# A change to a kernel

A Trainium2 kernel in raw Bass. Each change is traced through the code before it is run; then its result is given, and at the end why.

## The inputs

From the reference program:

~~~python
D_MODEL = 2048
BATCH = 1
SEQ = 256
DEPTH = 1
N_META = 16
BLOCK_Q = 128
D_MIX = D_MODEL
D_ATTN = D_MIX // 2
D_CONV = D_MIX - D_ATTN
ATTN_HEAD_DIM = 128
N_ATTN_HEADS = D_ATTN // ATTN_HEAD_DIM
CONV_GROUP_DIM = 128
N_CONV_GROUPS = D_CONV // CONV_GROUP_DIM
GROUP_DIM = 128
N_GROUPS = D_MIX // GROUP_DIM
CONV_WIDTH = 3
D_FF = -(-8 * D_MODEL // (3 * 256)) * 256
D_IN = 3 * D_ATTN + 3 * D_CONV + N_ATTN_HEADS
EPS = 1e-6
NEG = -1e30
HEAD_DIM = 128
ATTN_WIDTH = D_MODEL // 2
ATTN_HEADS = ATTN_WIDTH // HEAD_DIM
POOL_WIDTH = D_MODEL // 2
POOL_WINDOWS = (2, 4, 8, 16)
POOL_GROUPS = len(POOL_WINDOWS)
POOL_GROUP_WIDTH = POOL_WIDTH // POOL_GROUPS
DILATED_PATTERNS = ((128, 1), (512, 4), (2048, 16))
SUB_BLOCK = 128
D_FF_2 = 4 * D_MODEL
ROPE_THETA = 10000.0
LN_EPS = 1e-5
DEEPNORM_ALPHA = (2.0 * DEPTH) ** 0.25
DEEPNORM_BETA = (8.0 * DEPTH) ** -0.25
IN_WIDTH = 3 * ATTN_WIDTH + POOL_WIDTH + 2 * D_MODEL
_drawn_inputs = setup_inputs
def setup_inputs(seed=0):
    out = dict(first_inputs(seed))
    for name, value in second_inputs(seed + 1).items():
        if name != "x":
            out[name + "_2"] = value
    return out
def setup_inputs(seed=0):
    import zlib
    import numpy as np
    out = dict(_drawn_inputs(seed))
    spreads = {}
    factors = {'out_gain': 3.715,
     'norm_ffn': 5.068,
     'final_norm': 2.877,
     'pool_scale_2': 4.137,
     'ln_mix_b_2': 2.691,
     'ln_ff_b_2': 2.769}
    for name, (base, spread) in spreads.items():
        noise = np.random.default_rng([zlib.crc32(name.encode()), seed]).standard_normal(out[name].shape)
        drawn = base * np.exp(spread * noise) if base else spread * noise
        out[name] = __import__('jax').numpy.asarray(drawn.astype(out[name].dtype))
    for name, factor in factors.items():
        out[name] = (out[name] * factor).astype(out[name].dtype)
    return out
~~~

## The kernel

This version passes the check below. Parts that the changes do not touch are left out, as marked.

~~~python
from contextlib import ExitStack
import numpy as np
import concourse.bass as bass
from concourse import mybir
F32 = mybir.dt.float32
F32R = mybir.dt.float32r
I32 = mybir.dt.int32
ALU = mybir.AluOpType
ACT = mybir.ActivationFunctionType
AX_X = mybir.AxisListType.X
P = 128
D = 2048
KT = D // P
SEQ = 256
META = 16
TOK = META + SEQ
HEADS = 8
D_FF1 = 5632
D_FF2 = 8192
NEG = -1e30
RMS_EPS = 1e-6
LN_EPS = 1e-5
ALPHA = 2.0 ** 0.25
SCALE = float(P) ** -0.5
UNIT_K = 2
BLOCK = 4
UNIT = UNIT_K * BLOCK * P
RAW = 5
SPLIT = 4
OUT_BANKS = 6
HEAD_STEPS = 16
CONV_TOK = SEQ + 2
POOL_WINDOWS = (2, 4, 8, 16)
# ... lines 34 to 38 left out
REAL = slice(META, TOK)
PARAMS = {}
# ... lines 41 to 46 left out
N_PARAMS = _at
C_IDENT, C_FREQ, C_SIGN, C_RAMP = 0, P, P + 1, P + 2
N_CONST = C_RAMP + 4 * 16
class Tile:
    def __init__(self, n, stage, j, block):
        self.n, self.stage, self.j, self.block, self.tau = n, stage, j, block, None
class Block:
    def __init__(self, stage, weight, keys, units, operand, cols, kts, tail, group):
        self.stage, self.weight, self.units, self.operand, self.cols = stage, weight, units, operand, cols
        self.kts, self.tail, self.group, self.tiles = kts, tail, group, [Tile(None, stage, j, self) for j in keys]
class Plan:
    def __init__(self):
        self.blocks, self.stream, self.steps, self.first_step = [], [], [], {}
        self.tiles, self.finish, self.first_tile, self.last_tile = [], {}, {}, {}
# ... lines 61 to 83 left out
        for step in range(len(self.steps)):
# ... lines 85 to 122 left out
    for part in range(2):
# ... lines 124 to 143 left out
    def __init__(self, eng):
        self.e, self.passed = eng, {}
    def wait_ge(self, sem, value):
        if value > self.passed.get(id(sem), 0):
            self.e.wait_ge(sem, value)
            self.passed[id(sem)] = value
def two_blocks(nc, w, tokens, params, consts, mask1, mask2, positions, out):
# ... lines 151 to 154 left out
    with ExitStack() as ctx:
        def sb(name, shape, dt=F32):
            return ctx.enter_context(nc.sbuf_tensor(name, shape, dt))
        def sem(name):
            return ctx.enter_context(nc.semaphore(name))
# ... lines 160 to 175 left out
        ones = sb("ones", [P, P])
        row = sb("row", [P, TOK])
        shift = sb("shift", [P, SEQ])
        turn_tab = sb("turn_tab", [P, 2 * SEQ])
        cosr, sinr = turn_tab[:, 0:SEQ], turn_tab[:, SEQ:2 * SEQ]
        acc = sb("acc", [P, TOK])
        acc2 = sb("acc2", [P, SEQ])
# ... lines 183 to 186 left out
        work = [sb(f"work{i}", [P, TOK]) for i in range(8)]
        tiny = sb("tiny", [P, 3, 16])
        soft = sb("soft", [P, 2, 3, 2])
        ln_tiny = sb("ln_tiny", [P, 6, 4])
        ident = con[:, C_IDENT:C_IDENT + P]
        square_buf = (acc2, shift)
        out_bank = [ctx.enter_context(nc.psum_tensor(f"out_bank{i}", [P, 512], F32)) for i in range(OUT_BANKS)]
        side_bank = [ctx.enter_context(nc.psum_tensor(f"side_bank{i}", [P, 512], F32)) for i in range(2)]
        def bank_of(t):
            return out_bank[t.n % OUT_BANKS]
        def freed(t):
            return t.n + 1 - N_KEY_TILES
        def p_col(name, i):
            c = PARAMS[name] + i
            return par[:, c:c + 1]
# ... lines 202 to 223 left out
        rms_summed, rms_step, rms_spread, row_ready = (sem("rms_summed"), sem("rms_step"), sem("rms_spread"),
                                                       sem("row_ready"))
# ... lines 226 to 243 left out
        attn_gated, pool_gated, merged = sem("attn_gated"), sem("pool_gated"), sem("merged")
        ln_first, ln_centred, ln_squared, ln_summed = (sem("ln_first"), sem("ln_centred"), sem("ln_squared"),
                                                       sem("ln_summed"))
        ln_mean, ln_shift, ln_total, ln_step, ln_spread, ln_row, ln_warm = (
            sem("ln_mean"), sem("ln_shift"), sem("ln_total"), sem("ln_step"), sem("ln_spread"), sem("ln_row"),
            sem("ln_warm"))
        res_scaled, res_shifted, res_done = sem("res_scaled"), sem("res_shifted"), sem("res_done")
        ff_cols, ff_step, ff_squared = sem("ff_cols"), sem("ff_step"), sem("ff_squared")
        out_scaled_v, out_scaled_g, out_shifted_v, out_shifted_g, out_ready = (
            sem("out_scaled_v"), sem("out_scaled_g"), sem("out_shifted_v"), sem("out_shifted_g"), sem("out_ready"))
        last_step = {u: step for step, (_, units, _) in enumerate(steps) for u in units}
        block_of = {u: blk for blk in plan.blocks for u in blk.units}
        split_unit = [u for u in range(len(plan.stream)) if block_of[u].stage != "pool"]
        split_no = {u: m for m, u in enumerate(split_unit)}
        unit_reads = {}
        for blk in plan.blocks:
# ... lines 260 to 262 left out
        def unit_free(u):
            if u in unit_reads:
                return unit_read, unit_reads[u]
            return tile_done, block_of[u].tiles[-1].n + 1
# ... lines 267 to 274 left out
        def stage_tiles(*stages):
            return [t for t in plan.tiles if t.stage in stages]
# ... lines 277 to 279 left out
        N_KEY_TILES = first_tile["q", 0].n
# ... lines 281 to 297 left out
        def head_at(step, first):
            hd, rest = divmod(step - first, HEAD_STEPS)
            return hd if rest == 0 and 0 <= hd < HEADS else None
        def tiles_at(step, part, *stages):
            for t in finish.get(step - max(0, part - 1), ()):
                if t.stage in stages and t.stage != "pool":
                    yield t
# ... lines 305 to 322 left out
        FORGET = Q0 + 18
        SQUARE0 = 18
        RMS_AT = [(Q0, 2), (last_tile["out", 0].tau + 11, 3), (last_tile["down", 3].tau + 11, 3)]
        RMS_STARTS = [(0, P, TOK - P), (META, META + P), (META, META + P)]
        RMS_FROM = [0, META, META]
        rms_base = [0, 10, 19]
        LN_TILES = [stage_tiles("out2"), [t for t in stage_tiles("ff2") if t.block.group == 3]]
        LN_MEAN_AT = [tiles[3].tau + 9 for tiles in LN_TILES]
        LN_ROWS_AT = [(LN_TILES[0][15].tau + 8, 4), (LN_TILES[1][15].tau + 2, 1)]
        OUT0 = LN_ROWS_AT[1][0] + 5
        def centre_step(l, j):
            return LN_TILES[l][3].tau + 14 + 3 * j if j < 4 else LN_TILES[l][j].tau
        centre_at = [{}, {}]
        for l in range(2):
            for j in range(KT):
                centre_at[l].setdefault(centre_step(l, j), []).append(j)
        out_step = [OUT0 + j + (9 if j % 3 == 1 else 3) for j in range(KT)]
        out_order = sorted(range(KT), key=lambda j: (out_step[j], j))
        out_no = {j: i for i, j in enumerate(out_order)}
        END = OUT0 + KT + 8
        side_of, side_release = {}, []
        def sync_program(eng):
            s = Lane(eng)
            loaded = [0]
            def load_unit():
                m = loaded[0]
                weight, b, u = plan.stream[m]
                if m >= RAW:
                    old = m - RAW
                    if old in split_no:
                        s.wait_ge(lo_split, split_no[old] + 1)
                    else:
                        s.wait_ge(tile_done, block_of[old].tiles[-1].n + 1)
                s.e.dma_start(raw[:, m % RAW, :], w[weight][b, u]).then_inc(raw_landed[m % RAW], 16)
                loaded[0] += 1
            def load_tokens(i):
                s.e.dma_start(h[:, 2 * i:2 * i + 2, :], tokens[:, 2 * i:2 * i + 2, :]).then_inc(tokens_landed[i], 16)
            half = UNIT // 2
            weight, b, u = plan.stream[0]
            s.e.dma_start(raw[:, 0, 0:half], w[weight][b, u, :, 0:half]).then_inc(first_landed, 16)
            s.e.dma_start(raw[:, 0, half:UNIT], w[weight][b, u, :, half:UNIT]).then_inc(raw_landed[0], 16)
            loaded[0] = 1
            load_unit()
            load_tokens(1)
            load_unit()
            load_tokens(2)
            load_unit()
            load_unit()
            for i in range(3, KT // 2):
                load_tokens(i)
            s.e.dma_start(con[:, :], consts).then_inc(consts_landed, 16)
            s.e.dma_start(masks[:, 0:sum(KEYS1)], mask1).then_inc(masks_landed, 16)
            gu_units = [u for blk in plan.blocks if blk.stage == "gu" for u in blk.units]
            k2_units = [u for blk in plan.blocks if blk.stage == "k2" for u in blk.units]
            while loaded[0] < len(plan.stream):
                if loaded[0] == gu_units[14]:
                    s.wait_ge(rms_spread, 2)
                    s.e.dma_start(work[6][:, 0:SEQ].bitcast(I32), positions).then_inc(positions_landed, 16)
                if loaded[0] == k2_units[6]:
                    s.wait_ge(y_attn, HEADS)
                    s.e.dma_start(masks[:, :], mask2).then_inc(masks_landed, 16)
                load_unit()
            for i in range(KT // 2):
                s.wait_ge(out_ready, max(out_no[2 * i], out_no[2 * i + 1]) + 1)
                s.e.dma_start(out[:, 2 * i:2 * i + 2, :], h[:, 2 * i:2 * i + 2, REAL]).then_inc(outputs_stored, 16)
            s.wait_ge(outputs_stored, 16 * (KT // 2))
        def tensor_program(eng):
            t_ = Lane(eng)
            def take_side(kind, key, sem_free, value):
                i = len(side_release)
                if i >= 2:
                    t_.wait_ge(*side_release[i - 2])
                side_release.append((sem_free, value))
                side_of[kind, key] = side_bank[i % 2]
                return side_bank[i % 2]
            def wait_operand(blk, kt):
# ... lines 399 to 401 left out
                elif stage == "out":
                    t_.wait_ge(y1_split, max(y1_no[x] for x in range(kt + 1)) + 1)
                elif stage == "gu":
                    t_.wait_ge(norm_split, kt + 1)
# ... lines 406 to 420 left out
            def moving(blk, cols, kt):
                if blk.operand == "a":
                    lo, hi = {"all": (0, TOK), "pair": (META, TOK), "conv": (META - 2, TOK)}[cols]
                    return a_op[:, kt, 0, lo:hi], a_op[:, kt, 1, lo:hi], a_op[:, kt, :, lo:hi]
                hi = SEQ + 2 if cols == "affine" else SEQ
                return b_op[:, kt, 0, 0:hi], b_op[:, kt, 1, 0:hi], b_op[:, kt, :, 0:hi]
            def wait_bank(tile):
                if tile.n >= OUT_BANKS:
                    old = plan.tiles[tile.n - OUT_BANKS]
                    if old.n < N_KEY_TILES:
                        t_.wait_ge(k_copied, old.n + 1)
                    else:
                        t_.wait_ge(bank_free, freed(old))
# ... lines 434 to 449 left out
            def forget_product(blk):
                tile, slot = blk.tiles[0], split_no[blk.units[0]] % SPLIT
                to = bank_of(tile)[0:32 + HEADS, 0:TOK]
                t_.wait_ge(lo_split, split_no[blk.units[0]] + 1)
                wait_bank(tile)
                for kt in range(KT):
                    both = w_hi[:, slot, 64 * kt:64 * kt + 32 + HEADS]
                    t_.e.matmul(to, both, a_op[:, kt, 0, :], start=kt == 0, stop=False, skip_group_check=True)
                    mm = t_.e.matmul(to, both, a_op[:, kt, 1, :], start=False, stop=kt == KT - 1, skip_group_check=True)
                mm.then_inc(tile_done)
# ... lines 460 to 596 left out
            def second_mixer(step):
# ... lines 598 to 617 left out
                if (hd := head_at(step, U0 + 25)) is not None:
# ... lines 619 to 624 left out
                    t_.e.matmul(bank[:, P:SEQ], v[:, 1, hs], probs_t[:, SEQ:3 * P], start=False, stop=True,
                                skip_group_check=True).then_inc(attended2)
            def layer_norm(step):
                for l in range(2):
                    if step == LN_MEAN_AT[l]:
                        bank = take_side("ln_mean", l, ln_shift, l + 1)
                        t_.wait_ge(ln_first, 2 * l + 1)
                        t_.wait_ge(ln_summed, 31 * l + 3)
                        t_.e.matmul(bank[:, 0:SEQ], ones[:, :], acc[:, REAL], start=True, stop=True).then_inc(ln_mean)
                    at, gap = LN_ROWS_AT[l]
                    if step == at:
                        bank = take_side("ln_total", l, ln_step, 14 * l + 1)
                        t_.wait_ge(ln_summed, 31 * l + 31)
                        t_.wait_ge(ln_centred, KT * (l + 1))
                        t_.wait_ge(ln_squared, KT * (l + 1))
                        for i in range(2):
                            s = META + i * P
# ... lines 642 to 644 left out
                        for i in range(2):
                            t_.e.matmul(bank[:, 2 + i:3 + i], acc2[:, i * P:(i + 1) * P], ones[:, 0:1],
                                        start=True, stop=False)
                            mm = t_.e.matmul(bank[:, 2 + i:3 + i], last[:, i * P:(i + 1) * P], ones[:, 0:1],
                                             start=False, stop=True)
                        mm.then_inc(ln_total)
                    if step == at + 4 * gap:
                        b1 = take_side("ln_row", l, row_ready, 4 + l)
# ... lines 653 to 657 left out
                        b2 = take_side("ln_shift", l, ln_row, l + 1)
                        t_.wait_ge(ln_step, 14 * l + 14)
                        for i in range(2):
                            mm = t_.e.matmul(b2[:, i * P:(i + 1) * P], ones[:, :], work[5][:, i * P:(i + 1) * P],
                                             start=True, stop=True)
                        mm.then_inc(ln_spread)
            for step in range(END):
                if step < n_steps:
                    blk, units, x = steps[step]
                    if blk.stage == "pool":
                        pool_step(units)
                    elif blk.stage == "f":
                        forget_product(blk)
# ... lines 671 to 679 left out
        def scalar_program(eng):
            a = Lane(eng)
            def split_hi(m):
                u = split_unit[m]
                a.wait_ge(raw_landed[u % RAW], 16 * (u // RAW + 1))
                if m >= SPLIT:
                    a.wait_ge(*unit_free(split_unit[m - SPLIT]))
                a.e.copy(w_hi[:, m % SPLIT, :], raw[:, u % RAW, :]).then_inc(hi_split)
            def first_operand(kt):
                a.wait_ge(tokens_landed[kt // 2], 16)
                a.wait_ge(params_landed, 16)
                a.e.activation(a_op[:, kt, 0, :], h[:, kt, :], ACT.Copy, scale=p_col("norm_mix", kt)).then_inc(in1_hi)
            def first_square(kt):
                a.wait_ge(tokens_landed[kt // 2], 16)
                if kt == 0:
                    a.e.activation(acc[:, :], h[:, 0, :], ACT.Square).then_inc(square1_act)
                else:
                    if kt > 2:
                        a.wait_ge(square1_added, kt - 2)
                    a.e.activation(work[6 + (kt - 1) % 2][:, :], h[:, kt, :], ACT.Square).then_inc(square1_act)
            def copy_half(tile, y):
                a.wait_ge(tile_done, tile.n + 1)
                a.e.copy(y, bank_of(tile)[:, SEQ:2 * SEQ]).then_inc(half_copied)
# ... lines 703 to 824 left out
            def second_mixer(step):
# ... lines 826 to 843 left out
                for tile in tiles_at(step, 2, "gate"):
# ... lines 845 to 848 left out
                    if i == 16:
                        a.wait_ge(merged, 8)
                    a.e.activation(ytile[:, i % KT, :], work[i % 2][:, 0:SEQ], ACT.Sigmoid).then_inc(gate_ready)
                for tile in tiles_at(step, 1, "k2", "q2"):
# ... lines 853 to 859 left out
                for tile in tiles_at(step, 3, "bp"):
                    if tile.j >= 8:
                        a.wait_ge(merged, tile.j + 1)
                        a.e.copy(a_op[:, tile.j, 0, REAL], work[4 + tile.j % 4][:, 0:SEQ]).then_inc(merged_hi)
                if 0 <= step - BR2 < 8:
                    j = step - BR2
                    a.wait_ge(merged, j + 1)
                    a.wait_ge(tile_done, last_tile["gate", 1].n + 1)
                    a.e.copy(a_op[:, j, 0, REAL], q[:, j, :]).then_inc(merged_hi)
            def layer_norm(step):
                for l in range(2):
                    if step == LN_MEAN_AT[l]:
                        a.wait_ge(ln_mean, l + 1)
                        if l == 1:
                            a.wait_ge(res_shifted, KT)
                            a.wait_ge(ff_split, D_FF2 // P)
                        a.e.activation(shift[:, :], side_of["ln_mean", l][:, 0:SEQ], ACT.Copy,
                                       scale=4.0 / D).then_inc(ln_shift)
                    for j in centre_at[l].get(step - 1, ()) if step else ():
                        if j > 0:
                            ln_square(l, j)
                    for j in centre_at[l].get(step, ()):
                        if j == 0:
                            ln_square(l, j)
                    at, gap = LN_ROWS_AT[l]
                    if step == at:
                        a.wait_ge(set_up, 1)
                        a.e.activation(ln_tiny[:, 4, 0:1], ones[:, 0:1], ACT.Sqrt).then_inc(ln_warm)
                    if step == at + gap:
                        a.wait_ge(ln_step, 14 * l + 4)
                        a.e.activation(ln_tiny[:, 1, 0:2], ln_tiny[:, 2, 0:2], ACT.Sqrt).then_inc(ln_step)
                    if step == at + 4 * gap:
                        a.wait_ge(ln_spread, 2 * l + 1)
                        a.wait_ge(gate_scaled, len(gate_no))
                        if l == 1:
                            a.wait_ge(ff_split, D_FF2 // P)
                            a.wait_ge(res_scaled, KT)
                        a.e.copy(row[:, REAL], side_of["ln_row", l][:, 0:SEQ]).then_inc(row_ready)
            def ln_square(l, j):
                hr = h[:, j, REAL]
                a.wait_ge(ln_centred, KT * l + j + 1)
                if j == 0:
                    a.e.activation(acc2[:, :], hr, ACT.Square).then_inc(ln_squared)
                else:
                    if j >= 4:
                        a.wait_ge(ln_summed, 31 * l + 3 + 2 * (j - 3))
                    a.e.activation(work[j % 3][:, 0:SEQ], hr, ACT.Square).then_inc(ln_squared)
                if l == 0:
                    a.wait_ge(tile_done, last_tile["bp", 3].n + 1)
                    a.e.activation(b_op[:, j, 0, 0:SEQ], hr, ACT.Copy, scale=p_col("ln_mix_g", j)).then_inc(ln_hi)
            def second_ffn(step):
                for tile in tiles_at(step, 3, "ff1"):
                    g, slot = tile.block.group, tile.j
                    a.wait_ge(ff_squared, ff_base[g] + slot + 1)
                    a.wait_ge(tile_done, (last_tile["ff2", g - 1] if g else last_tile["out2", 0]).n + 1)
                    a.e.copy(a_op[:, slot, 0, REAL], work[slot % 4][:, 0:SEQ]).then_inc(ff_hi)
                j, rest = divmod(step - (FF0 + 39), 5)
                if rest == 0 and 0 <= j < KT:
                    a.wait_ge(res_shifted, j + 1)
                    a.e.activation(h[:, j, REAL], h[:, j, REAL], ACT.Identity, scale=p_col("ln_mix_g", j),
                                   bias=p_col("ln_mix_b", j)).then_inc(res_done)
                for j in range(KT):
                    if step == out_step[j]:
                        if j % 3 == 1:
                            a.wait_ge(out_shifted_g, j // 3 + 1)
                        else:
                            a.wait_ge(out_shifted_v, j - (j + 1) // 3 + 1)
                        a.e.activation(h[:, j, REAL], h[:, j, REAL], ACT.Identity, scale=p_col("ln_ff_g", j),
                                       bias=p_col("ln_ff_b", j)).then_inc(out_ready)
            def halves(step):
                for tile in finish.get(step, ()):
                    if tile.stage == "pool":
                        a.wait_ge(tile_done, tile.n + 1)
                        a.e.activation(b_op[:, 8 + tile.j, 0, 0:SEQ], bank_of(tile)[:, 0:SEQ], ACT.Copy,
                                       scale=p_col("pool_scale", tile.j)).then_inc(pooled_hi)
                    if tile.stage == "k":
                        a.wait_ge(tile_done, tile.n + 1)
# ... lines 937 to 1033 left out
        def vector_program(eng):
            v_ = Lane(eng)
            def split_lo(m):
                u = split_unit[m]
                v_.wait_ge(hi_split, m + 1)
                if u == f_unit:
                    high = w_hi[:, m % SPLIT, :].rearrange("p (k c) -> p k c", c=64)[:, :, 32:32 + HEADS]
                    whole = raw[:, u % RAW, :].rearrange("p (k c) -> p k c", c=64)[:, :, 32:32 + HEADS]
                    v_.e.tensor_tensor(high, whole, high.bitcast(F32), ALU.subtract).then_inc(lo_split)
                    return
                v_.e.tensor_tensor(w_lo[:, m % SPLIT, :], raw[:, u % RAW, :], w_hi[:, m % SPLIT, :].bitcast(F32),
                                   ALU.subtract).then_inc(lo_split)
            def first_operand(kt):
                v_.wait_ge(in1_hi, kt + 1)
                v_.e.scalar_tensor_tensor(a_op[:, kt, 1, :], h[:, kt, :], p_col("norm_mix", kt),
                                          a_op[:, kt, 0, :].bitcast(F32), ALU.mult, ALU.subtract).then_inc(in1_split)
            def add_square(kt):
                v_.wait_ge(square1_act, kt + 1)
                if kt > 1:
                    v_.wait_ge(square1_added, kt - 1)
                v_.e.tensor_tensor(acc[:, :], acc[:, :], work[6 + (kt - 1) % 2][:, :], ALU.add).then_inc(square1_added)
            def join(tile, y):
                v_.wait_ge(half_copied, joined_no[tile.n] + 1)
                v_.e.tensor_tensor(y, y, bank_of(tile)[:, 0:SEQ], ALU.add).then_inc(bank_free)
            def into_h(tile, first_scale=None):
                hr, bank, i = h[:, tile.j, REAL], bank_of(tile), added_no[tile.n]
                v_.wait_ge(tile_done, tile.n + 1)
                if first_scale is None:
                    v_.e.tensor_tensor(hr, hr, bank[:, 0:SEQ], ALU.add).then_inc(half_added)
                else:
                    v_.e.scalar_tensor_tensor(hr, hr, first_scale, bank[:, 0:SEQ], ALU.mult, ALU.add).then_inc(half_added)
                v_.wait_ge(half_added, i + 1)
                v_.e.tensor_tensor(hr, hr, bank[:, SEQ:2 * SEQ], ALU.add).then_inc(bank_free)
            def polish(ms, y, z, sem_, value):
                v_.wait_ge(sem_, value)
                v_.e.tensor_tensor(z, y, y, ALU.mult).then_inc(sem_)
                v_.wait_ge(sem_, value + 1)
                v_.e.tensor_tensor(z, z, ms, ALU.mult).then_inc(sem_)
                v_.wait_ge(sem_, value + 2)
                v_.e.tensor_scalar(z, z, -0.5, 1.5, ALU.mult, ALU.add).then_inc(sem_)
                v_.wait_ge(sem_, value + 3)
                v_.e.tensor_tensor(y, y, z, ALU.mult).then_inc(sem_)
# ... lines 1076 to 1211 left out
            def convolution(step):
                for tile in tiles_at(step, 3, "conv"):
                    what, j = tile.j
                    if what == "h":
                        y, u = work[2 + j % 2], work[j % 2][:, 0:SEQ]
                        v_.wait_ge(gated_c, j + 1)
                        v_.e.tensor_scalar(u, y[:, 0:SEQ], p_col("conv_w", j), None, ALU.mult).then_inc(conv_done)
                        for tap in (1, 2):
                            v_.wait_ge(conv_done, 3 * j + tap)
                            v_.e.scalar_tensor_tensor(u, y[:, tap:tap + SEQ], p_col("conv_w", 8 * tap + j), u,
                                                      ALU.mult, ALU.add).then_inc(conv_done)
# ... lines 1223 to 1237 left out
            def norm_operand(step):
                for r, stage, group, gain in ((1, "out", 0, "norm_ffn"), (2, "down", 3, "final_norm")):
                    for tile in tiles_at(step, 2, stage):
                        if tile.block.group == group:
                            j = tile.j
                            v_.wait_ge(norm_hi, KT * (r - 1) + j + 1)
                            v_.e.scalar_tensor_tensor(a_op[:, j, 1, REAL], h[:, j, REAL], p_col(gain, j),
                                                      a_op[:, j, 0, REAL].bitcast(F32), ALU.mult,
                                                      ALU.subtract).then_inc(norm_split)
# ... lines 1247 to 1391 left out
            def split_merged(j, src):
                v_.wait_ge(merged_hi, j + 1)
                v_.e.tensor_tensor(a_op[:, j, 1, REAL], src, a_op[:, j, 0, REAL].bitcast(F32),
                                   ALU.subtract).then_inc(merged_split)
            def centre(l, j):
                hr = h[:, j, REAL]
                v_.wait_ge(ln_shift, l + 1)
                v_.wait_ge(bank_free, freed(LN_TILES[l][j]))
                v_.e.tensor_tensor(hr, hr, shift[:, :], ALU.subtract).then_inc(ln_centred)
                if j == 0:
                    v_.wait_ge(ln_centred, KT * l + 1)
                    v_.e.tensor_copy(acc[:, REAL], hr).then_inc(ln_first)
            def layer_norm(step):
                for l in range(2):
# ... lines 1406 to 1412 left out
                        centre(l, j)
                    if step == LN_TILES[l][0].tau:
                        if l == 0:
                            v_.wait_ge(rms_summed, 3)
                        v_.wait_ge(bank_free, freed(LN_TILES[l][0]))
                        v_.e.tensor_copy(acc[:, REAL], h[:, 0, REAL]).then_inc(ln_first)
                    at, gap = LN_ROWS_AT[l]
                    y, z, o, m2 = (ln_tiny[:, i, 0:2] for i in (1, 2, 3, 0))
                    means = ln_tiny[:, 5, 0:4]
                    base = 14 * l
                    if step == at + gap:
                        v_.wait_ge(ln_total, l + 1)
                        v_.e.tensor_scalar(means, side_of["ln_total", l][:, 0:4], 1.0 / D, None,
                                           ALU.mult).then_inc(ln_step)
                        v_.wait_ge(ln_step, base + 1)
                        v_.e.tensor_tensor(z, means[:, 0:2], means[:, 0:2], ALU.mult).then_inc(ln_step)
                        v_.wait_ge(ln_step, base + 2)
                        v_.e.scalar_tensor_tensor(m2, means[:, 2:4], LN_EPS, z, ALU.add, ALU.subtract).then_inc(ln_step)
                        v_.wait_ge(ln_step, base + 3)
                        v_.e.reciprocal(z, m2).then_inc(ln_step)
                    if step == at + 3 * gap:
                        polish(m2, y, z, ln_step, base + 5)
                        v_.wait_ge(ln_step, base + 9)
                        v_.wait_ge(merged, KT)
                        for i in range(2):
                            v_.e.tensor_scalar(work[4][:, i * P:(i + 1) * P], ident, y[:, i:i + 1], None,
# ... lines 1439 to 1444 left out
                    if step == at + 4 * gap:
                        v_.wait_ge(ln_spread, 2 * l + 2)
                        v_.e.tensor_copy(shift[:, :], side_of["ln_shift", l][:, 0:SEQ]).then_inc(ln_row)
            def split_centred(j):
                v_.wait_ge(ln_hi, j + 1)
                v_.e.scalar_tensor_tensor(b_op[:, j, 1, 0:SEQ], h[:, j, REAL], p_col("ln_mix_g", j),
                                          b_op[:, j, 0, 0:SEQ].bitcast(F32), ALU.mult, ALU.subtract).then_inc(ln_split)
            def second_ffn(step):
                for tile in tiles_at(step, 4, "ff1"):
                    g, slot = tile.block.group, tile.j
                    v_.wait_ge(ff_hi, ff_base[g] + slot + 1)
                    v_.e.tensor_tensor(a_op[:, slot, 1, REAL], work[slot % 4][:, 0:SEQ],
                                       a_op[:, slot, 0, REAL].bitcast(F32), ALU.subtract).then_inc(ff_split)
                for tile in tiles_at(step, 1, "ff1"):
                    i = ff_base[tile.block.group] + tile.j
                    s = work[tile.j % 4]
                    y = s[:, 0:SEQ]
                    v_.wait_ge(ln_row, 1)
                    v_.wait_ge(ff_cols, i + 1)
                    v_.wait_ge(bank_free, freed(tile))
                    v_.e.scalar_tensor_tensor(y, shift[:, :], s[:, SEQ:SEQ + 1], y, ALU.mult, ALU.add).then_inc(ff_step)
                    v_.wait_ge(ff_step, 2 * i + 1)
                    v_.e.tensor_scalar(y, y, s[:, SEQ + 1:SEQ + 2], 0.0, ALU.add, ALU.max).then_inc(ff_step)
                for first, sem_, at in ((FF0 + 36, res_scaled, 0), (FF0 + 37, res_shifted, 1)):
                    j, rest = divmod(step - first, 5)
                    if rest == 0 and 0 <= j < KT:
                        hr = h[:, j, REAL]
                        if at == 0:
                            v_.wait_ge(row_ready, 4)
                            v_.wait_ge(ln_hi, KT)
                            v_.wait_ge(ln_total, 1)
                            v_.wait_ge(ln_split, KT)
                            v_.e.tensor_tensor(hr, hr, row[:, REAL], ALU.mult).then_inc(sem_)
                        else:
                            v_.wait_ge(res_scaled, j + 1)
                            v_.wait_ge(ln_row, 1)
                            v_.e.tensor_tensor(hr, hr, shift[:, :], ALU.add).then_inc(sem_)
                for j in range(KT):
                    if j % 3 != 1:
                        i = j - (j + 1) // 3
                        hr = h[:, j, REAL]
                        if step == OUT0 + j:
                            v_.wait_ge(row_ready, 5)
                            v_.wait_ge(ln_total, 2)
                            v_.wait_ge(ln_squared, 2 * KT)
                            v_.e.tensor_tensor(hr, hr, row[:, REAL], ALU.mult).then_inc(out_scaled_v)
                        if step == OUT0 + j + 1:
                            v_.wait_ge(out_scaled_v, i + 1)
                            v_.wait_ge(ln_row, 2)
                            v_.e.tensor_tensor(hr, hr, shift[:, :], ALU.add).then_inc(out_shifted_v)
            def evict(step):
                for tile in finish.get(step, ()):
                    if tile.stage == "pool":
                        j = tile.j
                        v_.wait_ge(pooled_hi, j + 1)
                        v_.e.scalar_tensor_tensor(b_op[:, 8 + j, 1, 0:SEQ], bank_of(tile)[:, 0:SEQ],
                                                  p_col("pool_scale", j), b_op[:, 8 + j, 0, 0:SEQ].bitcast(F32),
                                                  ALU.mult, ALU.subtract).then_inc(bank_free)
                    elif tile.stage == "q":
                        join(tile, work[tile.j % 4][:, 0:SEQ])
                    elif tile.stage == "gu":
                        join(tile, work[2 * (tile.j[1] % 2) + (tile.j[0] == "up")][:, 0:SEQ])
                    elif tile.stage in ("k2", "q2"):
                        join(tile, work[rope_no[tile.n] % 4][:, 0:SEQ])
                    elif tile.stage == "v2":
                        join(tile, work[tile.j % 4][:, 0:SEQ])
                    elif tile.stage == "u":
                        join(tile, work[tile.j % 2][:, 0:SEQ])
                    elif tile.stage == "gate":
                        join(tile, work[gate_no[tile.n] % 2][:, 0:SEQ])
                    elif tile.stage == "ba":
                        join(tile, work[tile.j % 4][:, 0:SEQ])
                    elif tile.stage == "bp":
                        join(tile, work[4 + tile.j % 4][:, 0:SEQ])
                    elif tile.stage == "out":
                        into_h(tile)
                    elif tile.stage == "down":
                        into_h(tile)
                    elif tile.stage == "out2":
                        v_.wait_ge(h_normed, tile.j + 1)
                        into_h(tile, ALPHA)
                    elif tile.stage == "ff2":
                        if tile.block.group == 0:
                            v_.wait_ge(res_done, tile.j + 1)
                        into_h(tile, ALPHA if tile.block.group == 0 else None)
                    elif tile.stage == "ff1":
                        s = work[tile.j % 4]
                        bank = bank_of(tile)
                        i = ff_base[tile.block.group] + tile.j
                        v_.wait_ge(tile_done, tile.n + 1)
                        if i < 4:
                            v_.wait_ge(ln_total, 1)
                        v_.wait_ge(row_ready, 4)
                        v_.e.tensor_copy(s[:, SEQ:SEQ + 2], bank[:, SEQ:SEQ + 2]).then_inc(ff_cols)
                        v_.wait_ge(ff_cols, i + 1)
                        v_.e.tensor_tensor(s[:, 0:SEQ], bank[:, 0:SEQ], row[:, REAL], ALU.mult).then_inc(bank_free)
# ... lines 1541 to 1578 left out
        def pool_program(eng):
# ... lines 1580 to 1598 left out
            def h_squares(step):
                for r, stage, group in ((1, "out", 0), (2, "down", 3)):
                    for tile in tiles_at(step, 2, stage):
                        if tile.block.group == group and tile.j > 0:
                            j = tile.j
                            g.wait_ge(h_squared, KT * (r - 1) + j + 1)
                            if j > 1:
                                g.wait_ge(h_summed, (KT - 1) * (r - 1) + j - 1)
                            g.e.tensor_tensor(acc[:, REAL], acc[:, REAL], square_buf[j % 2][:, :],
                                              ALU.add).then_inc(h_summed)
            def second_mixer(step):
# ... lines 1610 to 1622 left out
                for tile in tiles_at(step, 1, "u"):
# ... lines 1624 to 1635 left out
                    while span < win:
# ... lines 1637 to 1642 left out
                        g.e.tensor_tensor(o[:, lo:TOK], src[:, lo:TOK], src[:, lo - span:TOK - span],
                                          ALU.add).then_inc(u_added)
                        src, span, n = o, 2 * span, n + 1
                for tile in tiles_at(step, 1, "ba"):
# ... lines 1647 to 1652 left out
                for tile in tiles_at(step, 2, "bp"):
# ... lines 1654 to 1658 left out
                    if j < 8:
                        g.wait_ge(scored2, HEADS)
                    g.e.tensor_tensor(q[:, j, :] if j < 8 else y, y, ytile[:, sig, :], ALU.add).then_inc(merged)
            def layer_norm(step):
                for l in range(2):
                    for tile in tiles_at(step, 1, "out2" if l == 0 else "ff2"):
                        j = tile.j
                        if (l == 0 or tile.block.group == 3) and 1 <= j < 4:
                            g.wait_ge(bank_free, freed(tile))
                            g.wait_ge(ln_first, 2 * l + 1)
                            if j > 1:
                                g.wait_ge(ln_summed, 31 * l + j - 1)
                            g.e.tensor_tensor(acc[:, REAL], acc[:, REAL], h[:, j, REAL], ALU.add).then_inc(ln_summed)
                    for j in centre_at[l].get(step - 1, ()):
                        if 1 <= j < KT - 1:
                            n = 31 * l + 3 + 2 * (j - 1)
                            g.wait_ge(ln_first, 2 * l + 2)
                            g.wait_ge(ln_centred, KT * l + j + 1)
                            g.wait_ge(ln_summed, n)
                            g.e.tensor_tensor(acc[:, REAL], acc[:, REAL], h[:, j, REAL], ALU.add).then_inc(ln_summed)
                            g.wait_ge(ln_squared, KT * l + j + 1)
                            g.e.tensor_tensor(acc2[:, :], acc2[:, :], work[j % 3][:, 0:SEQ], ALU.add).then_inc(ln_summed)
            def second_ffn(step):
                for tile in tiles_at(step, 1, "ff1"):
                    i = ff_base[tile.block.group] + tile.j
                    y = work[tile.j % 4][:, 0:SEQ]
                    g.wait_ge(ff_step, 2 * i + 2)
                    g.e.tensor_tensor(y, y, y, ALU.mult).then_inc(ff_squared)
                for j in range(1, KT, 3):
                    hr = h[:, j, REAL]
                    if step == OUT0 + j:
                        g.wait_ge(row_ready, 5)
                        g.wait_ge(ln_total, 2)
                        g.wait_ge(ln_squared, 2 * KT)
                        g.e.tensor_tensor(hr, hr, row[:, REAL], ALU.mult).then_inc(out_scaled_g)
                    if step == OUT0 + j + 3:
                        g.wait_ge(out_scaled_g, j // 3 + 1)
                        g.wait_ge(ln_row, 2)
                        g.e.tensor_tensor(hr, hr, shift[:, :], ALU.add).then_inc(out_shifted_g)
            g.e.memset(ones[:, :], 1.0).then_inc(set_up)
            g.e.memset(probs[:, :, :], 0.0).then_inc(set_up)
            for step in range(END):
                convolution(step)
                h_squares(step)
                second_mixer(step)
# ... lines 1704 to 1711 left out
def pack_weight(m, tiles=None):
    rows, cols = m.shape
    m = m.reshape(rows // (UNIT_K * P), UNIT_K, P, cols // P, P)
    if tiles is not None:
        m = m[:, :, :, tiles, :]
    m = m.reshape(rows // (UNIT_K * P), UNIT_K, P, cols // (BLOCK * P), BLOCK * P)
    m = m.transpose(3, 0, 2, 1, 4)
    return np.ascontiguousarray(m).reshape(m.shape[0], m.shape[1], P, UNIT)
def feature_columns(vec):
    return vec.reshape(-1, P).T
# ... lines 1722 to 1741 left out
def kernel(**inputs):
# ... lines 1743 to 1777 left out
    def put(name, cols):
        params[0:cols.shape[0], PARAMS[name]:PARAMS[name] + cols.shape[1]] = cols
# ... lines 1780 to 1797 left out
    aps = {n: nc.dram_tensor(n, x.shape, mybir.dt.from_np(x.dtype), kind="ExternalInput").ap()
           for n, x in arrays.items()}
    out = nc.dram_tensor("out", (P, KT, SEQ), F32, kind="ExternalOutput").ap()
# ... lines 1801 to 1806 left out
~~~

## The check

Each version is built for the chip and then run in the instruction-level simulator with its race detector on. The run must end, and the outputs must be finite and agree with the reference within bounds. A version can fail by a data race, a semaphore race, a deadlock, NaN or inf, wrong values, a read of memory that it has not written, or a refusal by the build. The simulator fills memory that was never written with NaN and refuses most reads of bytes that still belong to an earlier tile.

## Change 1, to the kernel above

~~~diff
--- before.py
+++ after.py
@@ -249,8 +249,8 @@
             sem("ln_warm"))
         res_scaled, res_shifted, res_done = sem("res_scaled"), sem("res_shifted"), sem("res_done")
         ff_cols, ff_step, ff_squared = sem("ff_cols"), sem("ff_step"), sem("ff_squared")
-        out_scaled_v, out_scaled_g, out_shifted_v, out_shifted_g, out_ready = (
-            sem("out_scaled_v"), sem("out_scaled_g"), sem("out_shifted_v"), sem("out_shifted_g"), sem("out_ready"))
+        eps_added, end_mean, end_step = sem("eps_added"), sem("end_mean"), sem("end_step")
+        end_centred, end_scaled, out_ready = sem("end_centred"), sem("end_scaled"), sem("out_ready")
         last_step = {u: step for step, (_, units, _) in enumerate(steps) for u in units}
         block_of = {u: blk for blk in plan.blocks for u in blk.units}
         split_unit = [u for u in range(len(plan.stream)) if block_of[u].stage != "pool"]
@@ -328,18 +328,16 @@
         rms_base = [0, 10, 19]
         LN_TILES = [stage_tiles("out2"), [t for t in stage_tiles("ff2") if t.block.group == 3]]
         LN_MEAN_AT = [tiles[3].tau + 9 for tiles in LN_TILES]
-        LN_ROWS_AT = [(LN_TILES[0][15].tau + 8, 4), (LN_TILES[1][15].tau + 2, 1)]
-        OUT0 = LN_ROWS_AT[1][0] + 5
+        LN_ROWS_AT = [(LN_TILES[0][15].tau + 8, 4)]
+        LAST = LN_TILES[1][15].tau
+        PIECES = ((0, 4), (4, 8), (8, 12), (12, 14), (14, 16))
         def centre_step(l, j):
             return LN_TILES[l][3].tau + 14 + 3 * j if j < 4 else LN_TILES[l][j].tau
         centre_at = [{}, {}]
         for l in range(2):
             for j in range(KT):
                 centre_at[l].setdefault(centre_step(l, j), []).append(j)
-        out_step = [OUT0 + j + (9 if j % 3 == 1 else 3) for j in range(KT)]
-        out_order = sorted(range(KT), key=lambda j: (out_step[j], j))
-        out_no = {j: i for i, j in enumerate(out_order)}
-        END = OUT0 + KT + 8
+        END = LAST + 6
         side_of, side_release = {}, []
         def sync_program(eng):
             s = Lane(eng)
@@ -383,7 +381,7 @@
                     s.e.dma_start(masks[:, :], mask2).then_inc(masks_landed, 16)
                 load_unit()
             for i in range(KT // 2):
-                s.wait_ge(out_ready, max(out_no[2 * i], out_no[2 * i + 1]) + 1)
+                s.wait_ge(out_ready, 2 * i + 2)
                 s.e.dma_start(out[:, 2 * i:2 * i + 2, :], h[:, 2 * i:2 * i + 2, REAL]).then_inc(outputs_stored, 16)
             s.wait_ge(outputs_stored, 16 * (KT // 2))
         def tensor_program(eng):
@@ -631,6 +629,9 @@
                         t_.wait_ge(ln_first, 2 * l + 1)
                         t_.wait_ge(ln_summed, 31 * l + 3)
                         t_.e.matmul(bank[:, 0:SEQ], ones[:, :], acc[:, REAL], start=True, stop=True).then_inc(ln_mean)
+                    if l == 1:
+                        end_sums(step)
+                        continue
                     at, gap = LN_ROWS_AT[l]
                     if step == at:
                         bank = take_side("ln_total", l, ln_step, 14 * l + 1)
@@ -661,6 +662,21 @@
                             mm = t_.e.matmul(b2[:, i * P:(i + 1) * P], ones[:, :], work[5][:, i * P:(i + 1) * P],
                                              start=True, stop=True)
                         mm.then_inc(ln_spread)
+            def end_sums(step):
+                if step == LAST + 1:
+                    bank = take_side("end_sums", 0, row_ready, 5)
+                    t_.wait_ge(ln_summed, 62)
+                    t_.e.matmul(bank[:, 0:SEQ], ones[:, :], acc[:, REAL], start=True, stop=False, skip_group_check=True)
+                    t_.e.matmul(bank[:, SEQ:2 * SEQ], ones[:, :], acc2[:, :], start=True, stop=False,
+                                skip_group_check=True)
+                if step == LAST + 2:
+                    bank = side_of["end_sums", 0]
+                    t_.wait_ge(ln_centred, 2 * KT)
+                    t_.e.matmul(bank[:, 0:SEQ], ones[:, :], h[:, KT - 1, REAL], start=False, stop=True,
+                                skip_group_check=True).then_inc(ln_total)
+                    t_.wait_ge(ln_squared, 2 * KT)
+                    t_.e.matmul(bank[:, SEQ:2 * SEQ], ones[:, :], work[(KT - 1) % 3][:, 0:SEQ], start=False, stop=True,
+                                skip_group_check=True).then_inc(ln_total)
             for step in range(END):
                 if step < n_steps:
                     blk, units, x = steps[step]
@@ -881,6 +897,13 @@
                     for j in centre_at[l].get(step, ()):
                         if j == 0:
                             ln_square(l, j)
+                    if l == 1:
+                        if step == LAST + 1:
+                            a.e.activation(ln_tiny[:, 4, 0:1], ones[:, 0:1], ACT.Sqrt).then_inc(ln_warm)
+                        if step == LAST + 3:
+                            a.wait_ge(end_step, 2)
+                            a.e.activation(work[6][:, 0:SEQ], work[5][:, 0:SEQ], ACT.Sqrt).then_inc(end_step)
+                        continue
                     at, gap = LN_ROWS_AT[l]
                     if step == at:
                         a.wait_ge(set_up, 1)
@@ -918,14 +941,12 @@
                     a.wait_ge(res_shifted, j + 1)
                     a.e.activation(h[:, j, REAL], h[:, j, REAL], ACT.Identity, scale=p_col("ln_mix_g", j),
                                    bias=p_col("ln_mix_b", j)).then_inc(res_done)
-                for j in range(KT):
-                    if step == out_step[j]:
-                        if j % 3 == 1:
-                            a.wait_ge(out_shifted_g, j // 3 + 1)
-                        else:
-                            a.wait_ge(out_shifted_v, j - (j + 1) // 3 + 1)
-                        a.e.activation(h[:, j, REAL], h[:, j, REAL], ACT.Identity, scale=p_col("ln_ff_g", j),
-                                       bias=p_col("ln_ff_b", j)).then_inc(out_ready)
+                if step == LAST + 5:
+                    for c, (lo, hi) in enumerate(PIECES):
+                        a.wait_ge(end_scaled, c + 1)
+                        for j in range(lo, hi):
+                            a.e.activation(h[:, j, REAL], h[:, j, REAL], ACT.Identity, scale=p_col("ln_ff_g", j),
+                                           bias=p_col("ln_ff_b", j)).then_inc(out_ready)
             def halves(step):
                 for tile in finish.get(step, ()):
                     if tile.stage == "pool":
@@ -1416,6 +1437,9 @@
                             v_.wait_ge(rms_summed, 3)
                         v_.wait_ge(bank_free, freed(LN_TILES[l][0]))
                         v_.e.tensor_copy(acc[:, REAL], h[:, 0, REAL]).then_inc(ln_first)
+                    if l == 1:
+                        end_norm(step)
+                        continue
                     at, gap = LN_ROWS_AT[l]
                     y, z, o, m2 = (ln_tiny[:, i, 0:2] for i in (1, 2, 3, 0))
                     means = ln_tiny[:, 5, 0:4]
@@ -1479,19 +1503,48 @@
                             v_.wait_ge(res_scaled, j + 1)
                             v_.wait_ge(ln_row, 1)
                             v_.e.tensor_tensor(hr, hr, shift[:, :], ALU.add).then_inc(sem_)
-                for j in range(KT):
-                    if j % 3 != 1:
-                        i = j - (j + 1) // 3
-                        hr = h[:, j, REAL]
-                        if step == OUT0 + j:
-                            v_.wait_ge(row_ready, 5)
-                            v_.wait_ge(ln_total, 2)
-                            v_.wait_ge(ln_squared, 2 * KT)
-                            v_.e.tensor_tensor(hr, hr, row[:, REAL], ALU.mult).then_inc(out_scaled_v)
-                        if step == OUT0 + j + 1:
-                            v_.wait_ge(out_scaled_v, i + 1)
-                            v_.wait_ge(ln_row, 2)
-                            v_.e.tensor_tensor(hr, hr, shift[:, :], ALU.add).then_inc(out_shifted_v)
+            def end_norm(step):
+                z, vv, root = work[4][:, 0:SEQ], work[5][:, 0:SEQ], work[6][:, 0:SEQ]
+                r = row[:, REAL]
+                def centre_piece(c):
+                    lo, hi = PIECES[c]
+                    part = h[:, lo:hi, REAL]
+                    v_.e.tensor_tensor(part, part, shift[:, :].unsqueeze(1).to_broadcast([P, hi - lo, SEQ]),
+                                       ALU.subtract).then_inc(end_centred)
+                if step == LAST + 2:
+                    sums = side_of["end_sums", 0]
+                    v_.wait_ge(ln_total, 2)
+                    v_.wait_ge(ln_centred, 2 * KT)
+                    v_.e.tensor_scalar(shift[:, :], sums[:, 0:SEQ], 1.0 / D, None, ALU.mult).then_inc(end_mean)
+                    v_.wait_ge(end_mean, 1)
+                    v_.wait_ge(merged, KT)
+                    v_.e.tensor_tensor(z, shift[:, :], shift[:, :], ALU.mult).then_inc(end_step)
+                    v_.wait_ge(ln_total, 3)
+                    v_.wait_ge(end_step, 1)
+                    v_.e.scalar_tensor_tensor(vv, sums[:, SEQ:2 * SEQ], 1.0 / D, z, ALU.mult,
+                                              ALU.subtract).then_inc(end_step)
+                    v_.wait_ge(ln_squared, 2 * KT)
+                    v_.wait_ge(ln_summed, 62)
+                    centre_piece(0)
+                if step == LAST + 4:
+                    v_.wait_ge(end_step, 3)
+                    v_.wait_ge(res_scaled, KT)
+                    v_.wait_ge(ff_step, 2 * D_FF2 // P)
+                    v_.e.reciprocal(r, root).then_inc(end_step)
+                    v_.wait_ge(end_step, 4)
+                    v_.e.tensor_tensor(z, r, r, ALU.mult).then_inc(end_step)
+                    v_.wait_ge(end_step, 5)
+                    v_.e.scalar_tensor_tensor(z, z, -0.5, vv, ALU.mult, ALU.mult).then_inc(end_step)
+                    v_.wait_ge(end_step, 6)
+                    v_.e.scalar_tensor_tensor(r, z, 1.5, r, ALU.add, ALU.mult).then_inc(row_ready)
+                    v_.wait_ge(row_ready, 5)
+                    for c, (lo, hi) in enumerate(PIECES):
+                        if c:
+                            centre_piece(c)
+                        part = h[:, lo:hi, REAL]
+                        v_.wait_ge(end_centred, c + 1)
+                        v_.e.tensor_tensor(part, part, r.unsqueeze(1).to_broadcast([P, hi - lo, SEQ]),
+                                           ALU.mult).then_inc(end_scaled)
             def evict(step):
                 for tile in finish.get(step, ()):
                     if tile.stage == "pool":
@@ -1677,6 +1730,11 @@
                             g.wait_ge(ln_summed, n)
                             g.e.tensor_tensor(acc[:, REAL], acc[:, REAL], h[:, j, REAL], ALU.add).then_inc(ln_summed)
                             g.wait_ge(ln_squared, KT * l + j + 1)
+                            if l == 1 and j == 1:
+                                g.e.tensor_scalar(acc2[:, :], acc2[:, :], LN_EPS * D / P, None,
+                                                  ALU.add).then_inc(eps_added)
+                            if l == 1:
+                                g.wait_ge(eps_added, 1)
                             g.e.tensor_tensor(acc2[:, :], acc2[:, :], work[j % 3][:, 0:SEQ], ALU.add).then_inc(ln_summed)
             def second_ffn(step):
                 for tile in tiles_at(step, 1, "ff1"):
@@ -1684,17 +1742,6 @@
                     y = work[tile.j % 4][:, 0:SEQ]
                     g.wait_ge(ff_step, 2 * i + 2)
                     g.e.tensor_tensor(y, y, y, ALU.mult).then_inc(ff_squared)
-                for j in range(1, KT, 3):
-                    hr = h[:, j, REAL]
-                    if step == OUT0 + j:
-                        g.wait_ge(row_ready, 5)
-                        g.wait_ge(ln_total, 2)
-                        g.wait_ge(ln_squared, 2 * KT)
-                        g.e.tensor_tensor(hr, hr, row[:, REAL], ALU.mult).then_inc(out_scaled_g)
-                    if step == OUT0 + j + 3:
-                        g.wait_ge(out_scaled_g, j // 3 + 1)
-                        g.wait_ge(ln_row, 2)
-                        g.e.tensor_tensor(hr, hr, shift[:, :], ALU.add).then_inc(out_shifted_g)
             g.e.memset(ones[:, :], 1.0).then_inc(set_up)
             g.e.memset(probs[:, :, :], 0.0).then_inc(set_up)
             for step in range(END):
~~~

### Trace

1. The diff, in order.
 - Semaphores: `out_scaled_*` and `out_shifted_*` go; `eps_added`, `end_mean`, `end_step`, `end_centred`, `end_scaled` come.
 - Steps: `LN_ROWS_AT` keeps one entry; `LAST`, `PIECES` and a new `END` appear; `out_step` goes.
 - Sync: stores wait `out_ready` at 2i+2.
 - Tensor: `end_sums` puts two sums into one side bank, columns 0:256 and 256:512.
 - Scalar: warm-up Sqrt, Sqrt of `work[5]` into `work[6]`, final affine by pieces.
 - Vector: `end_norm` on `shift`, `work[4..6]`, `row`, `h`.
 - Pool: an epsilon term is added to `acc2`; its share of the final scaling goes.

2. Store order. `PIECES` covers 0..15 in order, so ACT issues the 16 affine writes with j = 0..15 and increments `out_ready` once each. Store i=0 needs 2, i=3 needs 8, i=7 needs 16. ACT is strict FIFO, so the count names the tiles. Closed by `s.wait_ge(out_ready, 2 * i + 2)`.

3. Pool sums for l=1. `n = 31 + 3 + 2(j-1)`: j=1 waits 34, j=2 waits 36, j=14 waits 60; two increments for j=14 reach 62. `end_sums` waits `ln_summed` 62, so `acc` and `acc2` hold tiles 0..14, and tile 15 is supplied by the matmuls at `LAST + 2`. Is `acc2` ready for the new `tensor_scalar`? It follows `ln_squared` >= 16+2, and tile 0's square is earlier on ACT. The next add waits `eps_added` 1. Value: LN_EPS·2048/128 per partition, times 128 partitions, divided by D, gives LN_EPS. Closed.

4. Semaphore totals. `ln_total` gets 1 in layer 0, then 2 and 3 from the two last matmuls. `row_ready` is 4 after layer 0 and becomes 5 at the last vector operation, matching `take_side("end_sums", 0, row_ready, 5)`. `end_step` goes 1 (z), 2 (vv), 3 (ACT Sqrt), 4, 5, 6. Each wait matches its producer. No cycle shows: ACT at `LAST + 3` needs `end_step` 2, which vector issues at `LAST + 2`; vector at `LAST + 4` needs 3.

5. Vector buffers. `shift` is overwritten at `LAST + 2` after `ln_centred` 32, so the last centring has finished reading it. `work[4]` and `work[5]` last served layer 0 and the merge; `merged` is waited, and the layer-0 matmuls reading `work[5]` precede row and shift completions long past. `row` waits `res_scaled` 16 and `ff_step` 2·64=128, after every `ff1` use of `row`. `centre_piece(0)` writes `h[0:4]` after `ln_squared` 32 and `ln_summed` 62, so no ACT or Pool read is pending there. Tile 15 is read by the mean matmul, complete at `ln_total` 2. The broadcast operand has shape [128, hi-lo, 256], matching `part`. No fault.

6. Tail of `end_norm`. `r = 1/sqrt(vv)`, `z = r²·(-0.5)·vv`, then `(z + 1.5)·r`: one Newton step. After `row_ready` 5, piece c is centred and scaled with `end_centred` c+1; ACT waits `end_scaled` c+1. The 1/2/3/4/5 counts agree. Nothing is lost from the removed Pool waits, since vector now does that work after `ln_total` and `ln_squared`.

7. The written bits in the `end_sums` bank. Issue order on PE:
 - `bank[:, 0:SEQ]`, `acc`, `start=True, stop=False`;
 - `bank[:, SEQ:2 * SEQ]`, `acc2`, `start=True, stop=False`;
 - `bank[:, 0:SEQ]`, `h[:, KT - 1, REAL]`, `start=False`;
 - `bank[:, SEQ:2 * SEQ]`, `work[0]`, `start=False`.
 Does the second start disturb the first group? The tile is [128, 512] fp32, exactly one 2 KiB bank. The Trainium skill, in "PSUM — Partial Sum Buffer", states that a starting matmul clears the bits of the whole bank over the quadrants it writes, so a first group's next non-starting matmul overwrites its partial sum. The second start therefore clears the bits of columns 0:256; the third matmul overwrites them with tile 15's sum alone. The sum over tiles 0..14 is lost. The second group is intact, as its bits are set by its own start.

8. Size of that error. `h` was already centred by the mean of tiles 0..3. What is lost is the residual mean, for unrelated features about std·sqrt(1/512 − 1/2048), near 0.04 std. Outputs stay finite, `vv` stays positive, and every feature of a token shifts by a few percent of the standard deviation. `skip_group_check=True` removes the simulator's objection.

9. Same bank, two engines. Vector runs `v_.wait_ge(ln_total, 2)` and then reads `sums[:, 0:SEQ]`. PE increments to 2 on its third matmul, then waits only `ln_squared` 2·KT and writes `bank[:, SEQ:2 * SEQ]`. Is there an order between that read and that write? PE's waits at `LAST + 2` are `ln_centred` and `ln_squared`, both satisfied by work earlier than the vector read; nothing waits on `end_mean` except vector itself. Vector waits `ln_total` 3 only before reading the second half. So the read of columns 0:256 and the write of columns 256:512 are unordered, over all 128 partitions of one bank. The skill's PSUM page says that disjoint columns of one bank and quadrant still collide between TensorE writes and VectorE reads, and that guarding must go by bank and quadrant.

10. Can timing hide step 9? ACT squares tile 15 after the same `ln_centred` 32 that releases the third matmul, so `ln_squared` 32 arrives about when that matmul ends, and the fourth follows at once. The vector read of 256 fp32 columns starts on the same event. Overlap is the expected case, and no semaphore forbids it. By contrast, layer 0 puts its row and shift spreads in two banks, `b1` and `b2`, since each has its own reader.

11. Remaining places. The ACT Sqrt reads `work[5]` after `end_step` 2 and writes `work[6]`; earlier users of `work[6]` lie in much earlier stages, part of whose lines are left out. `ones` was set long before the warm-up.

12. Weighing. Two faults come from sharing one bank: the lost partial sum (certain, but visible only in the comparison at the end) and an unordered PE write beside a vector read in the same bank, met while the run is under way with the race detector on. The access conflict is met first, so the forecast is a bank race; if the detector tracks columns only, wrong values follow.

Verdict before the run: it fails with a data race (chance of passing: 4 in 100).

### Result

The version failed with a data race.

~~~text
PsumBankConflict: PSUM bank conflict (core 0): DVE READ(side_bank0) and the earlier PE WRITE(side_bank0) both use PSUM bank 6, partitions 0-31, and nothing orders them: the earlier instruction is PE instruction #15314 and engine DVE is only synchronized with PE instructions through #15313.
Prior Instruction I-17071 :  PE Matmult wait:S[ln_squared]>=32 out=[dt.float32@side_bank0_set+256:[[512, 128], [1, 256]]] in=[dt.float32@work0_set:[[272, 128], [1, 256]], dt.float32@ones_set:[[128, 128], [1, 128]]] start_tensor_calc=False stop_tensor_calc=True tile_size=(128, 128) tile_position=(0, 0)  update:S[ln_total]++1
Current Instruction I-27986 : DVE TensorScalarPtr wait:S[ln_centred]>=32 out=[dt.float32@shift_set:[[256, 128], [1, 256]]] in=[dt.float32@side_bank0_set:[[512, 128], [1, 256]], 0.00048828125] op0=AluOpType.mult reverse0=False op1=AluOpType.bypass reverse1=False apply_transpose=False is_tensor_scalar_addr=False is_scalar_tensor_tensor=False is_tensor_tensor_scan=False negate_second_output=False  update:S[end_mean]++1
~~~

## Trying a fix

Step 9 found this conflict: DVE's read of `side_bank0` columns 0:256 is ordered through PE #15313, the third sum, but not #15314, the write at column 256. Step 7's second `start=True` loses a partial sum in the same bank and is mended too.

~~~diff
--- before.py
+++ after.py
@@ -668,5 +668,5 @@
                     t_.wait_ge(ln_summed, 62)
                     t_.e.matmul(bank[:, 0:SEQ], ones[:, :], acc[:, REAL], start=True, stop=False, skip_group_check=True)
-                    t_.e.matmul(bank[:, SEQ:2 * SEQ], ones[:, :], acc2[:, :], start=True, stop=False,
+                    t_.e.matmul(bank[:, SEQ:2 * SEQ], ones[:, :], acc2[:, :], start=False, stop=False,
                                 skip_group_check=True)
                 if step == LAST + 2:
@@ -1514,5 +1514,5 @@
                 if step == LAST + 2:
                     sums = side_of["end_sums", 0]
-                    v_.wait_ge(ln_total, 2)
+                    v_.wait_ge(ln_total, 3)
                     v_.wait_ge(ln_centred, 2 * KT)
                     v_.e.tensor_scalar(shift[:, :], sums[:, 0:SEQ], 1.0 / D, None, ALU.mult).then_inc(end_mean)
~~~

At `ln_total` 3 every PE write to the bank is complete before DVE reads it. The first start clears the whole bank's bits, so the `acc2` product overwrites its own columns and leaves the other sum's bits set. No cycle arises: `ln_squared` 32 needs nothing from `end_norm`. The remaining risk is a later fault in the new tail, such as a `work[6]` reader in left-out lines, or the value bounds. Chance of passing: 86 in 100.

The patched version passed the check.

The run confirms that the bank conflict is gone and that outputs agree with the reference; the patched version was not run on a chip. Waiting for `ln_total` 3 cures the conflict, and the one-bank layout stays. The `start=False` hunk mends step 7's slip by the written-bit rule, but no run tested it alone.

## Why change 1 failed

The deciding rule comes from the Trainium skill's "PSUM — Partial Sum Buffer": two engines are kept apart by bank and partition quadrant, so disjoint columns are no protection. Before the change the single `mm.then_inc(ln_total)` sat on the last matmul into that bank, and vector read only after it. On a chip, if the two accesses overlap in time, they raise `PSUM_COLLISION` and the reader mostly gets wrong data.

The trace in hindsight. The forecast was right, and step 9 decided it. One clause of step 9 is false: "both satisfied by work earlier than the vector read". The read waits for `ln_total` 2 and `ln_centred` 32; `ln_squared` 32 comes from ACT and is not ordered before it. Two smaller slips do not touch the verdict: step 4 calls the operation that brings `row_ready` to 5 the last vector operation, but the scaling by pieces follows it, and step 6 puts every piece's centring after `row_ready` 5, but piece 0 is centred at `LAST + 2`.

Step 7's second fault follows from the skill page, but no run shows it: the failing run ended before the comparison, and the patched version mends both faults at once. The error size in step 8 and the overlap in time in step 10 are estimates, not run. Step 11 on `work[6]` rests partly on left-out lines.

To carry over. When a change packs two accumulation groups into one PSUM bank, check by bank and quadrant, not by column: whether any TensorE write to the second half can run beside the read of the first, and whether the second `start=True` clears the bits of a group that is still open.
